# A change to a kernel

A Trainium2 kernel in raw Bass. Each change is traced through the code before it is run; then its result is given, and at the end why.

## The inputs

From the reference program:

~~~python
D_MODEL = 1024
BATCH = 1
SEQ = 256
DEPTH = 1
ROPE_THETA = 10000.0
NORM_EPS = 1e-6
Q_BLOCK = 128
MLA_HEADS = 8
MLA_NOPE_DIM = 64
MLA_ROPE_DIM = 32
MLA_QK_DIM = MLA_NOPE_DIM + MLA_ROPE_DIM
MLA_V_DIM = 64
MLA_Q_LORA = 768
MLA_KV_LORA = 256
MLA_WIDTH = MLA_HEADS * MLA_V_DIM
DIFF_HEADS = 4
DIFF_HEAD_DIM = 64
DIFF_V_DIM = 2 * DIFF_HEAD_DIM
DIFF_WIDTH = DIFF_HEADS * DIFF_V_DIM
N_BRANCHES = 2
IN_WIDTH = MLA_Q_LORA + MLA_KV_LORA + MLA_ROPE_DIM + 3 * DIFF_WIDTH + N_BRANCHES * D_MODEL
N_EXPERTS = 32
TOP_K = 4
D_EXPERT = D_MODEL
SWIGLU_ALPHA = 1.702
SWIGLU_LIMIT = 7.0
kernel_name = 'hybrid_mla_diffattn_gated_moe'
~~~

The reference program's inputs, by name, type and shape:

~~~text
x: float32 [1, 256, 1024]
attn_norm: float32 [1, 1024]
w_in: float32 [1, 1024, 4640]
mla_q_lat_norm: float32 [1, 768]
mla_kv_lat_norm: float32 [1, 256]
mla_w_uq: float32 [1, 768, 768]
mla_w_ukv: float32 [1, 256, 1024]
mla_q_norm: float32 [1, 96]
mla_k_norm: float32 [1, 96]
diff_q_norm: float32 [1, 64]
diff_k_norm: float32 [1, 64]
diff_lambda_q1: float32 [1, 64]
diff_lambda_k1: float32 [1, 64]
diff_lambda_q2: float32 [1, 64]
diff_lambda_k2: float32 [1, 64]
diff_subln: float32 [1, 128]
w_branch_mla: float32 [1, 512, 1024]
w_branch_diff: float32 [1, 512, 1024]
w_out: float32 [1, 1024, 1024]
ffn_norm: float32 [1, 1024]
w_router: float32 [1, 1024, 32]
b_router: float32 [1, 32]
w_mlp1: float32 [1, 32, 1024, 2048]
b_mlp1: float32 [1, 32, 2048]
w_mlp2: float32 [1, 32, 1024, 1024]
b_mlp2: float32 [1, 32, 1024]
~~~

## The kernel

This version passes the check below. Parts that the changes do not touch are left out, as marked.

~~~python
import math
from contextlib import ExitStack
import numpy as np
import concourse.bass as bass
from concourse import mybir
F32 = mybir.dt.float32
F32R = mybir.dt.float32r
I32 = mybir.dt.int32
ALU = mybir.AluOpType
ACT = mybir.ActivationFunctionType
AX = mybir.AxisListType
P = 128
SEQ, D = 256, 1024
NM = SEQ // P
KD = D // P
EPS = 1e-6
HA, NOPE, ROPE_A, VA = 8, 64, 32, 64
QK_A = NOPE + ROPE_A
Q_LORA, KV_LORA = 768, 256
KQ, KKV = Q_LORA // P, KV_LORA // P
HD, DD = 4, 64
SUB, DV = 2 * HD, 2 * DD
WA, WD = HA * VA, HD * DV
LAMBDA_INIT = 0.8 - 0.6 * math.exp(-0.3 * 0)
E, TOP_K, F = 32, 4, D
ALPHA, LIMIT = 1.702, 7.0
SLOTS = 64
ROUNDS = SEQ // SLOTS
PAIRS = E // 2
JOBS = ROUNDS * PAIRS
COLS = ROUNDS * E + 2
O_Q, O_KV = 0, Q_LORA
O_DQ = Q_LORA + KV_LORA + ROPE_A
O_DK, O_DV, O_GATE = O_DQ + WD, O_DQ + 2 * WD, O_DQ + 3 * WD
KVW = KV_LORA + ROPE_A
HALF = 512
RING, SLOT = 12, 2048
HEAD_RING = 8
BUFFERS = RING - 1 - HEAD_RING
HEAD_HOMES, HI_HOMES = (0, 1, 2, 3, 6, 7, 8, 9), (4, 5, 10)
DOUBLE, QUAD = 2 * SLOT, 4 * SLOT
EXTRA = 2
WIDE = RING // 2 + EXTRA
QUADS = WIDE // 2
ONCE = (46, 47, 59)
WIDE_FROM = 22
FRONT_PAIRS = 5
UP_HALVED = (6, 7)
# ... lines 49 to 55 stand in the diff
CYCLE = 2 * JOB_CHUNKS
FRONT, LAST = FRONT_PAIRS * JOB_CHUNKS, (PAIRS - FRONT_PAIRS) // 2
assert CYCLE % WIDE == 0 and ONCE[2] == FRONT - 1 and FRONT_PAIRS + 2 * LAST + 1 == PAIRS
BIG = 1e30
QKA_ORDER = (0, 4, 1, 5, 2, 6, 3, 7)
SENTINEL = 3e38
FAR = 1024.0
def head_chunks():
    out = []
    for c0, n in ((O_Q, Q_LORA // 2), (O_Q + Q_LORA // 2, Q_LORA // 2), (O_KV, KVW), (O_DQ, WD), (O_DK, WD)):
        out += [("w_in", k, KD // 2, c0, n) for k in (0, KD // 2)]
    out += [("w_uq", k, 2, 0, HA * QK_A) for k in range(0, KQ, 2)]
    out += [("w_ukv", 0, KKV, 0, HA * (NOPE + VA))]
    out += [("w_in", k, KD // 2, O_DV, WD) for k in (0, KD // 2)]
    for g in range(2 * D // HALF):
        out += [("w_in", k, KD // 2, O_GATE + g * HALF, HALF) for k in (0, KD // 2)]
    out += [("w_bd", 0, WD // P, h * HALF, HALF) for h in range(2)]
    out += [("w_ba", 0, WA // P, h * HALF, HALF) for h in range(2)]
    out += [("w_out", k, KD // 2, h * HALF, HALF) for h in range(2) for k in (0, KD // 2)]
    return out
HEAD = head_chunks()
NHEAD = len(HEAD)
FREE_AT = NHEAD - 6, NHEAD - 4, NHEAD - 3, NHEAD - 2, NHEAD, NHEAD
HALF_FREE = {3: NHEAD - 5, 4: NHEAD - 4, 5: NHEAD - 3, 6: NHEAD - 1}
SPLIT = [n for n, c in enumerate(HEAD) if c[0] not in ("w_uq", "w_ukv")]
def ring_place(n):
    return n - NHEAD - sum(c < n - NHEAD for c in ONCE)
def slot_of(n):
    if n - NHEAD in ONCE:
        return WIDE + ONCE.index(n - NHEAD)
    return ring_place(n) % WIDE
HALVED = [n for n in range(NHEAD, NHEAD + FRONT)
          if n - NHEAD not in ONCE and (slot_of(n) in HALF_FREE and ring_place(n) < WIDE or WIDE <= ring_place(n) < WIDE + 4)]
def in_quad(n):
    return WIDE_FROM <= n - NHEAD and n - NHEAD not in ONCE and (n ^ 1) - NHEAD not in ONCE
def transfers(s, end):
    return sum(2 if n in HALVED else 0 if in_quad(n) and n % 2 else 1 for n in range(NHEAD, end) if slot_of(n) == s)
def lap_of(n):
    return transfers(slot_of(n), n + 1)
QUAD_0 = (slot_of(NHEAD + FRONT - 2) // 2 + 1) % QUADS
assert NHEAD % 2 == 0 and all(slot_of(n) % 2 == n % 2 for n in range(NHEAD, NHEAD + FRONT - 1) if n - NHEAD not in ONCE)
def first_laps(s):
    return transfers(s, NHEAD + FRONT)
def quad_slot(at):
    return 2 * ((QUAD_0 + at) % QUADS)
def quad_lap(at):
    return first_laps(quad_slot(at)) + (QUAD_0 + at) // QUADS + (1 if (QUAD_0 + at) % QUADS >= QUAD_0 else 0)
def end_slot(c):
    return quad_slot(c // 2) + c % 2
SPLIT_AT = (JOB_CHUNKS + KD) // 2
def split_lap():
    return first_laps(quad_slot(SPLIT_AT) + 1) + 1
def end_lap(c):
    if c % 2 == 0:
        return quad_lap(c // 2) + JOB_CHUNKS // QUADS * LAST
    splits = LAST if end_slot(c) == quad_slot(SPLIT_AT) + 1 else 0
    return first_laps(end_slot(c)) + splits + sum(end_slot(i) == end_slot(c) for i in range(c + 1))
UP = [n for n, c in enumerate(HEAD) if c[0] in ("w_uq", "w_ukv")]
HEAD_AT = [P * sum(nk * cols for _, _, nk, _, cols in HEAD[:n]) for n in range(NHEAD)]
def chunk_index(matrix, k, c0):
    return next(n for n, (w, k0, nk, c, _) in enumerate(HEAD) if (w, c) == (matrix, c0) and k0 <= k < k0 + nk)
def build(nc, x, x_turned, g_turned, q_lat_norm, kv_lat_norm, b1, b2, head_w, expert_q, last_q, rows, out):
    ctx = ExitStack()
    with ctx:
        def sb(name, cols, dt=F32, parts=P):
            return ctx.enter_context(nc.sbuf_tensor(name, [parts, cols], dt))
        sems = {}
        def sem(name):
            if name not in sems:
                sems[name] = ctx.enter_context(nc.semaphore(name))
            return sems[name]
        with nc.sbuf_tensor("ring_s", [P, RING * SLOT], F32R) as ring_s, \
             nc.sbuf_tensor("feat_s", [P, KD * SEQ], F32R) as feat_s, \
# ... lines 129 to 133 left out
        feat_r = sb("feat_r", KD * SEQ)
# ... lines 135 to 141 left out
        qkT_r = sb("qkT_r", 2 * HA * SEQ)
# ... lines 143 to 146 left out
        partial = late_r[:, DOUBLE + 3 * HALF - SEQ:]
# ... lines 148 to 151 left out
        acc = v3(acc_r[:], NM)
# ... lines 153 to 183 left out
        ident, before, ones = sb("ident", P), sb("before", P), sb("ones", P)
# ... lines 185 to 203 left out
        weightT = sb("weightT", SEQ, parts=2 * E)
        fullest = sb("fullest", 2)
        fullest_i = sb("fullest_i", 1, I32)
# ... lines 207 to 214 left out
        def head_slot(n, cols=SLOT):
            s = HEAD_HOMES[n % HEAD_RING]
            return ring[:, s * SLOT:s * SLOT + cols]
# ... lines 218 to 222 left out
        def split_views(n):
            _, _, nk, _, cols = HEAD[n]
            lo = HEAD_HOMES[n % HEAD_RING] * SLOT
            lo = ring_s[:, lo:lo + nk * cols]
            if n == NHEAD - 2:
                return tok_s[:, 0:nk * cols], lo
            hi = HI_HOMES[(n if n < NHEAD - 2 else n - 2) % BUFFERS] * SLOT
            return ring_s[:, hi:hi + nk * cols], lo
# ... lines 231 to 246 left out
        def _(sp):
            for n, (_, _, nk, _, cols) in enumerate(HEAD):
                src = head_w[HEAD_AT[n]:HEAD_AT[n] + P * nk * cols].rearrange("(p n) -> p n", p=P)
                if n < 2:
                    for q in range(2):
                        c = slice(q * 2 * SEQ, (q + 1) * 2 * SEQ)
                        if n == 0:
                            sp.dma_start(tok_r[:, c], x_turned[:, c]).then_inc(sem(f"xT_landed{q}"), 16)
                        c = slice(q * 2 * cols, (q + 1) * 2 * cols)
                        sp.dma_start(head_slot(n, nk * cols)[:, c], src[:, c])\
                          .then_inc(head_landed[n] if q else sem(f"first_landed{n}"), 16)
                    if n == 0:
                        sp.dma_start(tok_r[:, 4 * SEQ:], x_turned[:, 4 * SEQ:]).then_inc(sem("xT_landed2"), 16)
                    continue
                if 4 <= n < 4 + NM:
                    sp.dma_start(acc[:, n - 4], x[(n - 4) * P:(n - 3) * P, :]).then_inc(sem(f"x_landed{n - 4}"), 16)
# ... lines 263 to 269 left out
                sp.dma_start(head_slot(n, nk * cols), src).then_inc(head_landed[n % HEAD_RING], 16)
            def load_half(n, a):
                pair, c = (n - NHEAD) // JOB_CHUNKS, (n - NHEAD) % JOB_CHUNKS
                part = slice(c % 2 * DOUBLE + a * SLOT, c % 2 * DOUBLE + (a + 1) * SLOT)
                sp.dma_start(slot(n)[:, a * SLOT:(a + 1) * SLOT], expert_q[pair, c // 2, :, part])\
                  .then_inc(landed[slot_of(n)], 16)
            firsts = [n for n in range(NHEAD, NHEAD + FRONT) if n - NHEAD not in ONCE]
            for n in firsts:
                place, s_ = ring_place(n), slot_of(n)
                if in_quad(n):
                    if n % 2 == 0:
                        pair, c = (n - NHEAD) // JOB_CHUNKS, (n - NHEAD) % JOB_CHUNKS
                        last = next(i for i in range(NHEAD, n) if i - NHEAD not in ONCE and ring_place(i) == place + 1 - WIDE)
                        sp.wait_ge(ring_used, last + 1)
                        home = pool_r[:, 0:QUAD] if s_ == 0 else ring[:, (s_ - EXTRA) * DOUBLE:(s_ - EXTRA) * DOUBLE + QUAD]
                        sp.dma_start(home, expert_q[pair, c // 2]).then_inc(landed[s_], 16)
                    continue
                if place >= WIDE:
                    before_n = next(i for i in range(NHEAD, n) if i - NHEAD not in ONCE and ring_place(i) == place - WIDE)
                    if n in HALVED:
                        sp.wait_ge(sem("half_used"), place - WIDE + 1)
                        load_half(n, 0)
                    sp.wait_ge(ring_used, before_n + 1)
                elif s_ == 0:
                    sp.wait_ge(sem("valued"), HD + HA // 2)
                elif s_ == 1:
                    sp.wait_ge(sem("qka_turned"), HA)
                    sp.wait_ge(sem("featT_ready"), 4)
                else:
                    if n in HALVED:
                        sp.wait_ge(ring_used, HALF_FREE[s_])
                        load_half(n, 0)
                    sp.wait_ge(ring_used, FREE_AT[s_ - EXTRA])
                if n in HALVED:
                    load_half(n, 1)
                else:
                    load_expert_chunk(sp, n, (n - NHEAD) % JOB_CHUNKS, (n - NHEAD) // JOB_CHUNKS)
            def load_pair(i, pair, cycle):
                for c in range(0, JOB_CHUNKS, 2):
                    at = (i * JOB_CHUNKS + c) // 2
                    sp.wait_ge(ring_used, CYCLE * cycle + NHEAD + FRONT + 2 * at + 1 - WIDE + 1)
                    if at == SPLIT_AT:
                        sp.dma_start(quad(at)[:, 0:DOUBLE], expert_q[pair, c // 2, :, 0:DOUBLE]).then_inc(landed[quad_slot(at)], 16)
                        sp.dma_start(quad(at)[:, DOUBLE:], expert_q[pair, c // 2, :, DOUBLE:]).then_inc(landed[quad_slot(at) + 1], 16)
                    else:
                        sp.dma_start(quad(at), expert_q[pair, c // 2]).then_inc(landed[quad_slot(at)], 16)
            with sp.Fori(0, LAST) as j:
                for i in range(2):
                    load_pair(i, FRONT_PAIRS + 2 * j + i, j)
            def end_home(c):
                return quad(c // 2)[:, c % 2 * DOUBLE:(c % 2 + 1) * DOUBLE]
            for c in range(KD):
                sp.wait_ge(ring_used, NHEAD + FRONT + CYCLE * LAST + c - WIDE + 1)
                at = c % 2 * DOUBLE
                if c in UP_HALVED:
                    sp.dma_start(end_home(c)[:, 0:SLOT], expert_q[PAIRS - 1, c // 2, :, at:at + SLOT])\
                      .then_inc(sem(f"up_landed{c}"), 16)
                    sp.dma_start(end_home(c)[:, SLOT:], expert_q[PAIRS - 1, c // 2, :, at + SLOT:at + DOUBLE])\
                      .then_inc(landed[end_slot(c)], 16)
                else:
                    sp.dma_start(end_home(c), expert_q[PAIRS - 1, c // 2, :, at:at + DOUBLE]).then_inc(landed[end_slot(c)], 16)
            for u, (q, part) in enumerate(UNITS):
                c = KD + u // 2
                home = end_home(c)[:, u % 2 * SLOT:(u % 2 + 1) * SLOT]
                if u % 2 == 0:
                    sp.wait_ge(ring_used, NHEAD + FRONT + CYCLE * LAST + c - WIDE + 1)
                if u < len(UNITS) - 1:
                    sp.dma_start(home, last_q[q, part]).then_inc(unit_landed[u], 16)
                else:
                    for a in range(2):
                        cols = slice(a * SLOT // 2, (a + 1) * SLOT // 2)
                        sp.dma_start(home[:, cols], last_q[q, part, :, cols]).then_inc(unit_landed[u + a], 16)
            sp.wait_ge(sem("counted"), 1)
            most = sp.value_load(fullest_i[0:1, 0:1], min_val=0, max_val=SEQ)
# ... lines 344 to 350 stand in the diff
                    sp.sem_inc(landed[end_slot(c)], 16)
                with sp.Fori(1, ROUNDS) as r:
                    with sp.If(most > r * SLOTS):
                        with sp.Fori(0, PAIRS // 2) as j:
                            load_pair(1, 2 * j, r * (PAIRS // 2) + j - (FRONT_PAIRS + 1) // 2)
                            load_pair(0, 2 * j + 1, r * (PAIRS // 2) + j - FRONT_PAIRS // 2)
                        sp.wait_ge(sem("rounds_added"), r)
                        for m in range(NM):
                            sp.dma_start(out[m * P:(m + 1) * P, :], acc[:, m]).then_inc(sem("stored"), 16)
                        sp.wait_ge(sem("stored"), 16 * STORES + 16 * NM * r)
                        sp.sem_inc(sem("round_steps"), 1)
        @block.gpsimd
        def _(pool):
            pool.memset(ones[:], 1.0).then_inc(sem("const_set"), 1)
            pool.memset(ident[:], 0.0).then_inc(sem("const_set"), 1)
            pool.memset(before[:], 1.0).then_inc(sem("const_set"), 1)
            pool.memset(mask, 0.0).then_inc(sem("const_set"), 1)
            pool.memset(eye[:], 0.0).then_inc(sem("const_set"), 1)
            pool.memset(eps[:], EPS).then_inc(sem("const_set"), 1)
            pool.memset(weight[:], 0.0).then_inc(sem("const_set"), 1)
            pool.memset(fold[:], 0.0).then_inc(sem("const_set"), 1)
            pool.wait_ge(sem("const_set"), 8)
            pool.affine_select(out=ident[:], in_=ident[:], compare_op=ALU.not_equal, fill=1.0, base=0,
                               pattern=[[-1, P]], channel_multiplier=1).then_inc(sem("ident_ready"), 1)
            for c in (0, 2 * P):
                pool.affine_select(out=mask[:, c:c + P], in_=mask[:, c:c + P], compare_op=ALU.is_ge, fill=-BIG,
                                   base=0, pattern=[[-1, P]], channel_multiplier=1).then_inc(sem("tables_ready"), 1)
            pool.affine_select(out=before[:], in_=before[:], compare_op=ALU.is_gt, fill=0.0, base=0,
                               pattern=[[1, P]], channel_multiplier=-1).then_inc(sem("tables_ready"), 1)
            for q in range(4):
                pool.affine_select(out=fold[:], in_=fold[:], compare_op=ALU.not_equal, fill=1.0, base=-E * q,
                                   pattern=[[-1, E]], channel_multiplier=1).then_inc(sem("const_set"), 1)
                pool.wait_ge(sem("const_set"), 9 + q)
            pool.tensor_copy(v3(eye[:, 0:ROUNDS * E], ROUNDS), fold[:].unsqueeze(1).broadcast_to([P, ROUNDS, E]))\
                .then_inc(sem("tables_ready"), 1)
            pool.iota(iota[:], pattern=[[1, SLOTS]], base=int(FAR), channel_multiplier=0,
                      allow_small_or_imprecise_dtypes=True).then_inc(sem("tables_ready"), 1)
            def gained_tables(out, gains, h, width, rot, tab0):
                half = rot // 2
                g1, g2 = (gains[:, (h + 1) * width - o:(h + 1) * width - o + half] for o in (rot, half))
                cos, sin = tab_v[:, :, tab0:tab0 + half], tab_v[:, :, tab0 + half:tab0 + rot]
                for j, (t, g) in enumerate(((cos, g1), (sin, g2), (cos, g2), (sin, g1))):
                    pool.tensor_tensor(out[:, :, h, j, :], t, g.unsqueeze(1).broadcast_to([P, NM, half]), ALU.mult)\
                        .then_inc(sem("tables_ready"), 1)
            pool.wait_ge(sem("small_landed"), 16)
            for h in range(2):
                gained_tables(rope_d, g_qkd, h, DD, DD, ROPE_A)
            for h in range(2):
                gained_tables(rope_a, g_qka, h, QK_A, ROPE_A, 0)
            pool.tensor_tensor(nope_gain, g_qka[:, 0:NOPE], g_qka[:, QK_A:QK_A + NOPE], ALU.mult)\
                .then_inc(sem("tables_ready"), 1)
            quarter = ROPE_A // 2
            def turned_parts(m):
                return [gate_r[:, m * D + i * 2 * HA * quarter:m * D + (i + 1) * 2 * HA * quarter] for i in range(4)]
            pool.wait_ge(sem("k_copied"), 6)
            pool.wait_ge(sem("unit_copied"), 22)
            pool.wait_ge(sem("qkd_ready"), 4 * NM)
            pool.wait_ge(sem("tables_ready"), TABLES)
            for m in range(NM):
                t4 = qka[:, m].rearrange("p (h n) d -> p h n d", h=2)
                x1, x2 = t4[:, :, :, NOPE:NOPE + quarter], t4[:, :, :, NOPE + quarter:]
                for j, (dst, x_) in enumerate(zip(turned_parts(m), (x1, x2, x2, x1))):
                    pool.tensor_tensor(dst.rearrange("p (h n d) -> p h n d", h=2, n=HA), x_,
                                       rope_a[:, m, :, j, :].unsqueeze(2).broadcast_to([P, 2, HA, quarter]), ALU.mult)\
                        .then_inc(sem("qka_rotated"), 1)
            for m in range(NM):
                pool.wait_ge(sem("qka_squared"), m + 1)
                pool.wait_ge(sem("qka_rotated"), 4 * m + 4)
                t4 = qka[:, m]
                a, b, c, d = (v3(t, 2 * HA) for t in turned_parts(m))
                pool.tensor_tensor(t4[:, :, NOPE:NOPE + quarter], a, b, ALU.subtract).then_inc(sem("qka_scaled"), 1)
                pool.tensor_tensor(t4[:, :, NOPE + quarter:], c, d, ALU.add).then_inc(sem("qka_scaled"), 1)
# ... lines 423 to 437 left out
        def _(pe):
            def turn(dst, src, rows=P):
                return pe.transpose(dst, src, ident[0:rows, 0:rows])
            def split_part(banks, n, ks, ms=range(NM)):
                name, k0, nk, _, cols = HEAD[n]
# ... lines 443 to 447 left out
                for m in ms:
                    for k in ks:
                        for left, right in ((0, hi), (0, lo), (1, hi)):
                            mm = pe.matmul(banks[m][:, 0:cols], featT[left][:, first + k, m * P:(m + 1) * P], right[:, k - k0, :],
# ... lines 452 to 471 left out
            def first_part(n, ks, hi_sem, hi_count, lo_sem, lo_count):
                banks, cols = unit(0), HEAD[n][4]
# ... lines 474 to 476 left out
                for left, right in ((0, hi), (1, hi), (0, lo)):
# ... lines 478 to 481 left out
                    for k in ks:
                        for m in range(NM):
                            mm = pe.matmul(banks[m][:, 0:cols], featT[left][:, k, m * P:(m + 1) * P],
# ... lines 485 to 578 left out
            def pair_values(i):
# ... lines 580 to 583 left out
                for kt, c in ((0, slice(0, SEQ)), (1, slice(P, SEQ))):
# ... lines 585 to 696 left out
            def h_turn(h, m):
                pe.wait_ge(sem("h_ready"), 2 * h + m + 1)
                for i in range(4):
                    k = 4 * h + i
                    mm = turn(bank[4 + 2 * h + m][:, i * P:(i + 1) * P], acc[:, m, k * P:(k + 1) * P])
# ... lines 702 to 732 left out
            def last_quarter(chunk, ks, a):
                pe.wait_ge(sem("lo_ready"), 2 * SPLIT.index(chunk))
                hi, lo = (v3(v, HEAD[chunk][2]) for v in split_views(chunk))
                cols = slice(a * HALF // 2, (a + 1) * HALF // 2)
                for k in ks:
                    for left, right in ((0, hi), (0, lo), (1, hi)):
                        mm = pe.matmul(bank[1 if a else 3][:, 0:HALF // 2], featT[left][:, k, P:], right[:, k - HEAD[chunk][1], cols],
# ... lines 740 to 750 left out
            part_logits(0, slice(0, SEQ))
# ... lines 752 to 763 left out
            for a in range(2):
                pe.wait_ge(sem("h_ready"), 4 + a)
                for i in range(2):
                    k = 4 + 2 * a + i
                    mm = turn(bank[7 - a][:, i * P:(i + 1) * P], acc[:, 1, k * P:(k + 1) * P])
                mm.then_inc(sem("t_turned"), 1)
            pe.wait_ge(sem("tT_copied"), 5)
            part_logits(1, slice(P, SEQ)).then_inc(sem("partials"), 1)
# ... lines 772 to 788 left out
            def weights_turn():
                pe.wait_ge(sem("placed"), NM + 2 * NM * (ROUNDS - 1) + 1)
                for m in range(NM):
                    mm = turn(bank[2][0:2 * E, SEQ + m * P:SEQ + (m + 1) * P], weight_v[:, m, 0:2 * E])
# ... lines 793 to 891 left out
                    for k in range(KD):
                        if first and f == 0:
                            if k in (1, 4):
                                first_gather(1, range(4, 6) if k == 1 else range(6, KD))
                            if k in (0, 2, 6):
                                pe.wait_ge(sem("xT_copied"), (0, 2, 6).index(k) + 1)
                        elif f == 0 and k % 4 == 0:
                            pe.wait_ge(sem("xT_copied"), 2 * j + k // 4 + 2)
                        c = (f * KD + k) // 2
                        if end and c in UP_HALVED and k % 2 == 0:
                            pe.wait_ge(sem(f"up_landed{c}"), 16)
                            two = end_block(c)
                        elif k % 2 == 0 or end and c in UP_HALVED:
                            two = pair_arrive(i, cycle, c, end)
                        w = two.rearrange("p (k e g n) -> p k e g n", k=2, e=2, g=2)[:, k % 2]
                        late = first
                        for g, b in enumerate((bank[2 * f], bank[2 * f + 1])):
                            for e in range(2):
                                mm = pe.matmul(b[e * SLOTS:(e + 1) * SLOTS, :], xT[:, k, e * SLOTS:(e + 1) * SLOTS],
                                               w[:, e, g, :], start=(late and k == 0), stop=(k == KD - 1),
                                               skip_group_check=True)
                        if k % 2:
                            mm.then_inc(ring_used, 1)
                        elif first and f == 0:
                            mm.then_inc(sem("half_used"), 1)
                        if late and k == (1 if f else 5):
                            pe.wait_ge(sem("b1_landed"), 16)
                            start_u(f, j, False)
                        if f == 1 and k == 5:
                            pe.wait_ge(sem("act_ready0"), j + 1)
                            turn_act(0)
                if end:
                    end_down(j)
                    return
                for c in range(4):
                    h = c // 2
                    if h == 0:
                        pe.wait_ge(sem(f"aT_copied{c}"), j + 1)
                    four = pair_arrive(i, cycle, 8 + c, again=not ahead)
                    w = four.rearrange("p (k e n) -> p k e n", k=4, e=2)
                    for q in range(4):
                        k = 4 * (c % 2) + q
                        for e in range(2):
                            mm = pe.matmul(bank[4 + h][e * SLOTS:(e + 1) * SLOTS, :],
                                           aT[k // 4][:, k % 4, e * SLOTS:(e + 1) * SLOTS], w[:, q, e, :],
                                           start=(k == 0), stop=(k == KD - 1), skip_group_check=True)
                        if c == 2 and q == 3:
                            mm.then_inc(ring_used, 1)
                            pe.wait_ge(sem("gatedT_copied"), j + 1)
                            if ahead:
                                pe.wait_ge(sem("xT_copied"), 2 * j + 5)
                            if second:
                                pe.wait_ge(sem("weightT_steps"), 2)
                            scatter(0, j, second)
                    if c != 2:
                        mm.then_inc(ring_used, 1)
                    if c == 0:
                        pe.wait_ge(sem("act_ready1"), j + 1)
                        turn_act(1)
                        gated_turn(j)
                        if first:
                            count_tokens()
                        if second:
                            weights_turn()
                        if ahead:
                            pe.wait_ge(sem("onehot_ready"), j + 2)
                            gather(0)
                if ahead:
                    pe.wait_ge(sem("acc_added"), 4 * j + 2)
                    start_u(0, j + 1)
                if first:
                    pe.wait_ge(sem("counted"), 1)
                scatter(1, j, second)
# ... lines 965 to 975 stand in the diff
                with pe.Fori(1, ROUNDS) as r:
                    with pe.If(most > r * SLOTS):
                        with pe.Fori(0, PAIRS // 2) as j:
                            pair(1, r * (PAIRS // 2) + j - (FRONT_PAIRS + 1) // 2, ahead=False)
                            pair(0, r * (PAIRS // 2) + j - FRONT_PAIRS // 2, ahead=False)
        @block.scalar
        def _(act):
            act.dma_start(g_col[:], g_turned).then_inc(sem("gain_landed"), 16)
            def x_hi(k):
                act.activation(featT[0][:, k], xT_raw[:, k], ACT.Copy, scale=g_col[:, k:k + 1]).then_inc(sem("x_hi"), 1)
            def x_square(m):
                act.wait_ge(sem(f"x_landed{m}"), 16)
                act.activation(qkd_r[:, m * D:(m + 1) * D], acc[:, m], ACT.Square, accum_out=ssq[:, m:m + 1])\
                   .then_inc(sem("x_squared"), 1)
            def chunk_hi(n, halves=1):
                if n:
                    act.wait_ge(head_landed[n % HEAD_RING], 16 * (n // HEAD_RING + 1))
                if n == NHEAD - 2:
                    act.wait_ge(sem("merged_turned"), 2 * NM)
                elif n >= BUFFERS:
                    act.wait_ge(ring_used, (n if n < NHEAD - 2 else n - 2 + BUFFERS) - BUFFERS + 1)
                _, _, nk, _, cols = HEAD[n]
                for a in range(halves):
                    c = slice(a * nk * cols // halves, (a + 1) * nk * cols // halves)
                    ins = act.copy(split_views(n)[0][:, c], head_slot(n, nk * cols)[:, c])
                    if a == halves - 1:
                        ins.then_inc(sem("hi_ready"), 1)
                    else:
                        ins.then_inc(sem("first_hi"), 1)
            def split_hi(i, halves=1):
                chunk_hi(SPLIT[i], halves)
            act.wait_ge(sem("const_set"), 8)
            act.activation(ssq[:, 63:64], eps[:], ACT.Copy)
            act.wait_ge(sem("gain_landed"), 16)
            hi, raw = split_views(0)[0], head_slot(0, HEAD[0][2] * HEAD[0][4])
            def first_hi(k):
                c = slice(k * HEAD[0][4], (k + 1) * HEAD[0][4])
                act.copy(hi[:, c], raw[:, c]).then_inc(sem("first_hi"), 1)
            def second_hi(q):
                c = slice(q * 2 * HEAD[1][4], (q + 1) * 2 * HEAD[1][4])
                act.copy(split_views(1)[0][:, c], head_slot(1, HEAD[1][2] * HEAD[1][4])[:, c])\
                   .then_inc(sem("hi_ready" if q else "first_hi"), 1)
            for q in range(2):
                act.wait_ge(sem(f"xT_landed{q}"), 16)
                x_hi(2 * q)
                x_hi(2 * q + 1)
                act.wait_ge(head_landed[0] if q else sem("first_landed0"), 16)
                first_hi(2 * q)
                first_hi(2 * q + 1)
            act.wait_ge(sem("xT_landed2"), 16)
            x_hi(4)
            x_hi(5)
            act.wait_ge(sem("first_landed1"), 16)
            second_hi(0)
            x_hi(6)
            x_hi(7)
            act.wait_ge(head_landed[1], 16)
            second_hi(1)
            split_hi(2, 2)
            split_hi(3)
            x_square(0)
            x_square(1)
            split_hi(4)
            act.wait_ge(sem("x_squared"), NM)
            act.activation(ssq[:, 0:NM], ssq[:, 0:NM], ACT.Sqrt, bias=eps[:], scale=1.0 / D).then_inc(sem("x_norm_steps"), 1)
            act.wait_ge(sem("x_norm_steps"), 2)
            def project_copy(u, m, dst, n):
                act.activation(dst, bank[2 * (u % 4) + m][:, 0:n], ACT.Copy, scale=rstd[:, m:m + 1])\
                   .then_inc(sem("unit_copied"), 1)
            for u, c0 in enumerate((O_Q, O_Q + Q_LORA // 2, O_KV)):
                if u:
                    split_hi(2 * u + 3)
                act.wait_ge(ring_used, chunk_index("w_in", 4, c0) + 1)
# ... lines 1049 to 1256 left out
            def last_square(a):
                act.wait_ge(sem("h_ready"), 4 + a)
                act.wait_ge(sem("h_squared"), 3 + a)
                act.activation(spare[:, NM * P:NM * P + HALF // 2], acc[:, 1, HALF + a * HALF // 2:HALF + (a + 1) * HALF // 2],
                               ACT.Square, accum_out=ssq[:, 53:54] if a else ssq[:, 60:61]).then_inc(sem("h_squared"), 1)
            def h_square(h, m):
# ... lines 1263 to 1265 left out
                act.activation(spare[:, NM * P:NM * P + HALF], acc[:, m, h * HALF:(h + 1) * HALF],
# ... lines 1267 to 1272 left out
            def t_scale(m):
# ... lines 1274 to 1276 left out
                act.activation(t_sb[:, m], acc[:, m], ACT.Copy, scale=rstd[:, 54 + m:55 + m]).then_inc(sem("t_scaled"), 1)
# ... lines 1278 to 1294 left out
            def pair(j, first=False, second=False, end=False):
# ... lines 1296 to 1306 left out
                act.copy(gatedT, bank[2][:, 0:SEQ]).then_inc(sem("gatedT_copied"), 1)
                if second:
                    act.copy(weightT[:], bank[2][0:2 * E, SEQ:]).then_inc(sem("weightT_steps"), 1)
# ... lines 1310 to 1328 left out
            most = act.value_load(fullest_i[0:1, 0:1], min_val=0, max_val=SEQ)
            with act.If(most > SLOTS):
                act.sem_inc(sem("y_copied0"), 1)
                with act.Fori(1, ROUNDS) as r:
                    with act.If(most > r * SLOTS):
# ... lines 1334 to 1336 left out
        def _(dve):
# ... lines 1338 to 1344 left out
            def split_lo(i, halves=(0, 1)):
                n = SPLIT[i]
                _, _, nk, _, cols = HEAD[n]
# ... lines 1348 to 1352 left out
                for a in halves:
                    c = slice(a * nk * cols // 2, (a + 1) * nk * cols // 2)
                    tt(lo[:, c], head_slot(n, nk * cols)[:, c], hi[:, c], ALU.subtract).then_inc(sem("lo_ready"), 1)
# ... lines 1356 to 1395 left out
            def up_lo(i):
                n = UP[i]
                _, _, nk, _, cols = HEAD[n]
                hi, lo = split_views(n)
                dve.wait_ge(sem("hi_ready"), n)
                tt(lo, head_slot(n, nk * cols), hi, ALU.subtract).then_inc(sem("up_ready"), 1)
# ... lines 1402 to 1485 left out
            def pair_out(i):
                dve.wait_ge(sem("valued"), HD + i + 1)
                dve.tensor_copy(o_aT[:, i, :], bank[4 + i % 2][:, 0:SEQ]).then_inc(sem("headed"), 1)
# ... lines 1489 to 1594 left out
            def h_add(h, m):
                c = slice(h * HALF, (h + 1) * HALF)
                tt(acc[:, m, c], bank[2 * h + m][:], acc[:, m, c], ALU.add).then_inc(sem("h_ready"), 1)
# ... lines 1598 to 1645 left out
            for a in range(2):
# ... lines 1647 to 1651 left out
                tt(acc[:, 1, c], bank[1 if a else 3][:, 0:HALF // 2], acc[:, 1, c], ALU.add).then_inc(sem("h_ready"), 1)
# ... lines 1653 to 1664 left out
            for m in range(NM):
                dve.wait_ge(sem("router_exped"), m + 1)
                link(tt(expd_v[:, m], expd_v[:, m], chosen_v[:, m], ALU.mult))
                link(dve.tensor_reduce(gsum[:, m:m + 1], expd_v[:, m], AX.X, ALU.add))
                link(dve.reciprocal(grec[:, m:m + 1], gsum[:, m:m + 1]))
                ts(weight_v[:, m, 0:E], expd_v[:, m], grec[:, m:m + 1], None, ALU.mult).then_inc(sem("weights_ready"), 1)
            def onehots(j):
                for m in range(NM):
                    ins = tt(onehot[:, m], iota_b, spread(place_v[:, m, bass.ds(2 * j, 2)]), ALU.is_equal)
                return ins
            def picks(j):
                return dve.tensor_copy(pick, spread(eye[:, bass.ds(2 * j, 2)]))
            def pair(j, first=False, ahead=True, again=False, end=False):
                if again:
                    xT_copy(j, 6)
                dve.wait_ge(sem("onehot_ready"), j + 1)
                if first:
                    dve.wait_ge(sem("weights_ready"), NM)
                else:
                    dve.wait_ge(sem("gated_turned"), j)
                for m in range(NM):
                    ins = tt(gated[:, m], onehot[:, m], spread(weight_v[:, m, bass.ds(2 * j, 2)]), ALU.mult)
                ins.then_inc(sem("gated_ready"), 1)
                dve.wait_ge(sem("gathered"), 2 * j + 3)
                dve.wait_ge(sem("gated_ready"), j + 1)
                onehots(j + 1).then_inc(sem("onehot_ready"), 1)
                for f in range(2):
                    dve.wait_ge(ring_used, JOB_CHUNKS * j + NHEAD + KD // 2 * (f + 1))
                    if f == 1:
                        dve.wait_ge(sem("act_turned0"), j + 1)
                    elif not first:
                        dve.wait_ge(sem("act_turned1"), j)
                    ts(glu, bank[2 * f][:], LIMIT, None, ALU.min).then_inc(sem(f"glu_ready{f}"), 1)
                    ts(lin, bank[2 * f + 1][:], LIMIT, -LIMIT, ALU.min, ALU.max).then_inc(sem(f"lin_ready{f}"), 1)
                    dve.wait_ge(sem(f"glu_ready{f}"), j + 1)
                    dve.wait_ge(sem(f"lin_ready{f}"), 2 * j + 1)
                    stt(lin, lin, 1.0, glu, ALU.add, ALU.mult).then_inc(sem(f"lin_ready{f}"), 1)
                    dve.wait_ge(sem(f"lin_ready{f}"), 2 * j + 2)
                    dve.wait_ge(sem(f"sig_ready{f}"), j + 1)
                    tt(act_out, lin, sig, ALU.mult).then_inc(sem(f"act_ready{f}"), 1)
                picks(j + 1).then_inc(sem("pick_ready"), 1)
                if first:
                    dve.wait_ge(sem("counts"), 1)
                    link(dve.tensor_reduce(fullest[:, 0:1], bank[3][:, 0:E], AX.X, ALU.max))
                    dve.tensor_copy(fullest_i[:], fullest[:, 0:1]).then_inc(sem("counted"), 1)
                if ahead:
                    xT_copy(j + 1, 0)
                if end:
                    for q in range(4):
                        for m in range(NM):
                            dve.wait_ge(sem("quarter_scattered"), NM * q + m + 1)
                            a = acc[:, m, q * QUARTER:(q + 1) * QUARTER]
                            tt(a, bank[SCATTER_BANKS[q][m]][:, 0:QUARTER], a, ALU.add).then_inc(sem("quarter_added"), 1)
                    return
                for i in range(2 * NM):
                    h, m = i // NM, i % NM
                    if i == 2:
                        dve.wait_ge(ring_used, JOB_CHUNKS * j + NHEAD + JOB_CHUNKS)
                        dve.tensor_copy(y_sb[:, HALF:], bank[5][:]).then_inc(sem("y_copied1"), 1)
                    dve.wait_ge(sem("scattered"), 4 * j + i + 1)
                    a = acc[:, m, h * HALF:(h + 1) * HALF]
                    tt(a, bank[i][:], a, ALU.add).then_inc(sem("acc_added"), 1)
            pair(0, first=True)
            dve.memset(place_v[:, :, ROUNDS * E:], 0.0).then_inc(sem("placed"), 1)
            for m in range(NM):
                for r in range(1, ROUNDS):
                    ts(place_v[:, m, r * E:(r + 1) * E], place_v[:, m, 0:E], -float(SLOTS * r), None, ALU.add)\
                        .then_inc(sem("placed"), 1)
                    dve.tensor_copy(weight_v[:, m, r * E:(r + 1) * E], weight_v[:, m, 0:E]).then_inc(sem("placed"), 1)
            dve.wait_ge(sem("placed"), NM + 2 * NM * (ROUNDS - 1) + 1)
            with dve.Fori(1, PAIRS - 1) as j:
                pair(j)
            pair(PAIRS - 1, ahead=False, end=True)
# ... lines 1738 to 1743 stand in the diff
                    with dve.If(most > r * SLOTS):
                        dve.wait_ge(sem("stored"), 16 * STORES + 16 * NM * (r - 1))
                        dve.sem_inc(sem("round_steps"), 1)
                        with dve.Fori(0, PAIRS) as p_:
                            pair(r * PAIRS + p_, ahead=False, again=True)
                        dve.wait_ge(sem("acc_added"), 4 * PAIRS * (r + 1))
                        dve.sem_inc(sem("rounds_added"), 1)
TABLES = 5 + 17
ROW_PARTS = (NM * (ROPE_A + DD), 2 * DD, 2 * QK_A, 4 * DD, DV, E, KD * E, KD)
def rope_tables():
    cols = []
    for dim in (ROPE_A, DD):
        inv = (1.0 / (np.float32(10000.0) ** (np.arange(0, dim, 2, dtype=np.float32) / np.float32(dim)))).astype(np.float32)
        ang = np.arange(SEQ, dtype=np.float32)[:, None] * inv[None, :]
        cols += [np.cos(ang).astype(np.float32), np.sin(ang).astype(np.float32)]
    tabs = np.concatenate(cols, axis=1)
    return np.ascontiguousarray(tabs.reshape(NM, P, -1).transpose(1, 0, 2).reshape(P, -1))
def head_weights(by_name):
    parts = []
    for name, k0, nk, c0, cols in HEAD:
        block = by_name[name][k0 * P:(k0 + nk) * P, c0:c0 + cols]
        parts.append(block.reshape(nk, P, cols).transpose(1, 0, 2).reshape(-1))
    return np.concatenate(parts)
def expert_weights(w1, w2):
    up = w1.reshape(PAIRS, 2, KD, P, 2, 2, HALF).transpose(0, 5, 2, 3, 1, 4, 6).reshape(PAIRS, 2 * KD, P, SLOT)
    down = w2.reshape(PAIRS, 2, 2, 4, P, 2, HALF).transpose(0, 5, 2, 4, 3, 1, 6).reshape(PAIRS, 4, P, DOUBLE)
    up = up.reshape(PAIRS, KD, 2, P, SLOT).transpose(0, 1, 3, 2, 4).reshape(PAIRS, KD, P, DOUBLE)
    both = np.concatenate([up, down], axis=1)
    quads = both.reshape(PAIRS, JOB_CHUNKS // 2, 2, P, DOUBLE).transpose(0, 1, 3, 2, 4)
    return quads.reshape(PAIRS, JOB_CHUNKS // 2, P, QUAD)
def last_down(w2):
    blocks = w2[-2:].reshape(2, 2, 4, P, 4, QUARTER).transpose(4, 1, 3, 2, 0, 5)
    return np.ascontiguousarray(blocks).reshape(4, 2, P, SLOT)
def row_params(a):
    rows = np.concatenate([a["diff_q_norm"], a["diff_k_norm"], a["mla_q_norm"], a["mla_k_norm"], a["diff_lambda_q1"],
                           a["diff_lambda_q2"], a["diff_lambda_k1"], a["diff_lambda_k2"], a["diff_subln"], a["b_router"]])
    w_rt = a["w_router"].reshape(KD, P, E).transpose(1, 0, 2).reshape(P, KD * E)
    g_ffn = a["ffn_norm"].reshape(KD, P).T
    return np.ascontiguousarray(np.concatenate([rope_tables(), np.broadcast_to(rows, (P, rows.size)), w_rt, g_ffn], axis=1))
def kernel(**inputs):
    import concourse.bacc as _bacc
    from concourse.bass_utils import run_bass_kernel_spmd as _run
    nc = _bacc.Bacc("TRN2", target_bir_lowering=False, num_devices=1, dynamic_dma_scratch_size=1024)
    a = {name: np.ascontiguousarray(value)[0] for name, value in inputs.items()}
    laid = {"x": a["x"],
            "x_turned": np.ascontiguousarray(a["x"].reshape(SEQ, KD, P).transpose(2, 1, 0)).reshape(P, KD * SEQ),
            "g_turned": np.ascontiguousarray(np.concatenate([a["attn_norm"], a["diff_subln"]]).reshape(KD + 1, P).T)}
    laid |= {name: a[name] for name in ("mla_q_lat_norm", "mla_kv_lat_norm", "b_mlp1", "b_mlp2")}
    laid["head_w"] = head_weights({"w_in": a["w_in"], "w_uq": a["mla_w_uq"], "w_ukv": a["mla_w_ukv"],
                                   "w_bd": a["w_branch_diff"], "w_ba": a["w_branch_mla"], "w_out": a["w_out"]})
    laid["expert_q"] = expert_weights(a["w_mlp1"], a["w_mlp2"])
    laid["last_q"] = last_down(a["w_mlp2"])
    laid["b_mlp1"] = np.ascontiguousarray(a["b_mlp1"].reshape(E, 4, HALF).transpose(1, 0, 2)).reshape(4 * E, HALF)
    laid["b_mlp2"] = np.ascontiguousarray(a["b_mlp2"].reshape(E, 2, 2, HALF // 2).transpose(2, 1, 0, 3)).reshape(2, 2 * E, HALF // 2)
    laid["rows"] = row_params(a)
    arrays = {f"in_{name}": value for name, value in laid.items()}
    args = [nc.dram_tensor(f"in_{name}", value.shape, F32, kind="ExternalInput").ap() for name, value in laid.items()]
    out = nc.dram_tensor("out_h", [SEQ, D], F32, kind="ExternalOutput").ap()
    build(nc, *args, out)
    r = _run(nc, [arrays], core_ids=[0])
    return r.results[0]["out_h"].reshape(1, SEQ, D)
~~~

## The check

Each version is built for the chip and then run in the instruction-level simulator with its race detector on. The run must end, and the outputs must be finite and agree with the reference within bounds. A version can fail by a data race, a semaphore race, a deadlock, NaN or inf, wrong values, a read of memory that it has not written, or a refusal by the build. The simulator fills memory that was never written with NaN and refuses most reads of bytes that still belong to an earlier tile.

## Change 1, to the kernel above

~~~diff
--- before.py
+++ after.py
@@ -49,7 +49,7 @@
 QUARTER = HALF // 2
 UNITS = ((0, 0), (1, 0), (0, 1), (1, 1), (2, 0), (2, 1), (3, 0), (3, 1))
 Y_BANKS, SCATTER_BANKS = (4, 5, 6, 7), ((0, 1), (2, 3), (0, 1), (4, 5))
-STORES = 6
+EARLY_STORES, STORES = 4, 2
 WARM = 11
 FIRST_PARTS, FIRST_BANKS = (range(2), range(2, 6), range(6, KD)), (6, 7, 5)
 JOB_CHUNKS = 3 * KD // 2
@@ -344,7 +344,9 @@
             for q, cols in ((1, slice(0, HALF)), (2, slice(HALF, HALF + QUARTER)), (3, slice(HALF + QUARTER, D))):
                 for m in range(NM):
                     sp.wait_ge(sem("quarter_added"), NM * q + m + 1)
-                    sp.dma_start(out[m * P:(m + 1) * P, cols], acc[:, m, cols]).then_inc(sem("stored"), 16)
+                    sp.dma_start(out[m * P:(m + 1) * P, cols], acc[:, m, cols])\
+                      .then_inc(sem("stored" if q == 3 else "early_stored"), 16)
+            sp.wait_ge(sem("early_stored"), 16 * EARLY_STORES)
             sp.wait_ge(sem("stored"), 16 * STORES)
             with sp.If(most > SLOTS):
                 for c in range(KD, JOB_CHUNKS, 2):
@@ -965,11 +967,12 @@
             pair(0, None, first=True)
             for i in range(1, FRONT_PAIRS):
                 pair(i, None, second=(i == FRONT_PAIRS - 1))
+            most = pe.value_load(fullest_i[0:1, 0:1], min_val=0, max_val=SEQ)
             with pe.Fori(0, LAST) as j:
                 pair(0, j)
                 pair(1, j)
             pair(0, LAST, ahead=False, end=True)
-            most = pe.value_load(fullest_i[0:1, 0:1], min_val=0, max_val=SEQ)
+            pe.wait_ge(sem("early_stored"), 16 * EARLY_STORES)
             with pe.If(most > SLOTS):
                 pe.sem_inc(sem("scattered"), 2 * NM)
                 pe.wait_ge(sem("quarter_added"), 4 * NM)
@@ -1738,6 +1741,7 @@
             dve.wait_ge(sem("quarter_added"), 4 * NM)
             most = dve.value_load(fullest_i[0:1, 0:1], min_val=0, max_val=SEQ)
             with dve.If(most > SLOTS):
+                dve.wait_ge(sem("early_stored"), 16 * EARLY_STORES)
                 dve.sem_inc(sem("acc_added"), 2 * NM)
                 dve.sem_inc(sem("y_copied1"), 1)
                 with dve.Fori(1, ROUNDS) as r:
~~~

### Trace

1. The hunks.
   - Constants: `STORES = 6` becomes `EARLY_STORES, STORES = 4, 2`.
   - SP tail: the stores of `acc` quarters to `out` increment `early_stored` for q = 1, 2 and `stored` for q = 3. A wait on `early_stored` at 64 is added, and the wait on `stored` becomes 32.
   - PE: `value_load` of `fullest_i` moves from after the last pair to before the `LAST` loop. A wait on `early_stored` at 64 is added before the `If`, outside it.
   - DVE: the same wait is added as the first instruction inside its `If`.

2. Counts on the SP queue. The loop has q in (1, 2, 3) and m in (0, 1), so six DMAs. For q = 1 and q = 2 there are 2 × 2 = 4, each adding 16 to `early_stored`: 64 = 16 × `EARLY_STORES`. For q = 3 there are 2, giving 32 = 16 × `STORES`. Each first wait asks for the full total of its semaphore, so no subset of the DMAs can meet it. The Trainium skill's DMA page says an intermediate value does not tell which bytes have landed, and that only the full count does. Both waits use full counts, which closes this.

3. Could later increments of `stored` confuse a wait? In the overflow rounds SP waits on `16 * STORES + 16 * NM * r`: for r = 1, 32 + 32 = 64; for r = 3, 128. Two stores per round add 32, and each round's stores follow `sp.wait_ge(sem("rounds_added"), r)`. DVE waits on `16 * STORES + 16 * NM * (r - 1)`: 32 at r = 1, 64 at r = 2, 96 at r = 3. These are the totals before that round's stores. DVE raises `rounds_added` only after its own wait, so round r's increments cannot help to meet DVE's wait for round r. `early_stored` gets no increment after its four. No ambiguity is found.

4. Does DVE still wait for all six reads of `acc` before rewriting it? Columns 0 to 767 belong to the early stores. The DVE `If` now begins with `dve.wait_ge(sem("early_stored"), 16 * EARLY_STORES)`, and the `stored` wait precedes `pair(r * PAIRS + p_, ...)`. The pair's `tt(a, bank[i][:], a, ALU.add)` therefore follows both waits. SP also waits for both before issuing the round's writes to `out`, so writes to the same DRAM rows are ordered. The suspicion of a lost write-after-read edge closes on that added DVE line.

5. The moved PE load: is `fullest_i` written before it? DVE writes it in `pair(0, first=True)` with `dve.tensor_copy(fullest_i[:], fullest[:, 0:1]).then_inc(sem("counted"), 1)`. PE runs `pair(0, None, first=True)`, whose end has `if first: pe.wait_ge(sem("counted"), 1)` before `scatter(1, j, second)`. The moved load comes after pairs 0 to 4 on PE, thus after that wait. The only printed write of `fullest_i` is under `if first`, so the value cannot change between the new place and the old. The early read is ordered and returns the same count.

6. Does the loaded value survive the loop? `most` is now live across `with pe.Fori(0, LAST) as j` (LAST = (16 − 5) // 2 = 5) and pair 15. The language gives a register as a value through `snap()`; nothing printed rewrites this one. The same value is already read inside `with pe.Fori(1, ROUNDS) as r`, with a nested loop, so it must survive back edges there too. One further live value beside a single loop index gives no visible shortage.

7. Can the new PE wait hang? It needs four SP stores, whose last gate is `quarter_added` ≥ 2·2 + 1 + 1 = 6. DVE produces counts 1 to 8 in the `end` branch, gated by `quarter_scattered`, which concerns PE scatters of the last pair. PE issues `pair(0, LAST, ahead=False, end=True)` before the wait, so DVE's additions need nothing later from PE. SP's own `most` load waits on `counted`, long since met. The body of `end_down` is left out, but the call stands before the wait. SP's stores are unconditional, so the wait is met also when `most <= SLOTS`. No cycle is found.

8. Inside the overflow branch, DVE waits for early stores before `sem_inc(sem("acc_added"), 2 * NM)`. SP's path to those stores depends only on `quarter_added`, already 8 by DVE's earlier wait. PE's own `sem_inc` merely comes later. No cycle arises here.

9. New name: `sem("early_stored")` is created by the lazy helper, first in the SP block, and shared through `sems`. It takes one more hardware semaphore; the total cannot be formed with parts left out. No tensor grows and no operand changes engine.

10. Weighing: the riskiest access is the DVE rewrite of `acc` columns 0 to 767 against the early stores, closed by the added DVE wait of 64. The moved load is closed by PE's `counted` wait in pair 0. No fault remains in the printed lines; only the unseen semaphore total leaves a small doubt. The forecast is that the version passes.

Verdict before the run: it passes the check (chance of passing: 93 in 100).

### Result

The version passed the check.

## Why change 1 passed

A near version failed with a semaphore race:

~~~text
SemaphoreRace: PE (I-3241) waits for semaphore $138 stored >= 64, which can be met by SP (I-373) (incremented it to 16), SP (I-375) (incremented it to 32), SP (I-377) (incremented it to 48), SP (I-379) (incremented it to 64) and also by SP (I-377) (incremented it to 48), SP (I-379) (incremented it to 64), SP (I-381) (incremented it to 80), SP (I-383) (incremented it to 96): on hardware the wait may pass after either.
~~~

From that version to this one:

~~~diff
--- before.py
+++ after.py
@@ -50,5 +50,5 @@
 UNITS = ((0, 0), (1, 0), (0, 1), (1, 1), (2, 0), (2, 1), (3, 0), (3, 1))
 Y_BANKS, SCATTER_BANKS = (4, 5, 6, 7), ((0, 1), (2, 3), (0, 1), (4, 5))
-STORES = 6
+EARLY_STORES, STORES = 4, 2
 WARM = 11
 FIRST_PARTS, FIRST_BANKS = (range(2), range(2, 6), range(6, KD)), (6, 7, 5)
@@ -345,5 +345,7 @@
                 for m in range(NM):
                     sp.wait_ge(sem("quarter_added"), NM * q + m + 1)
-                    sp.dma_start(out[m * P:(m + 1) * P, cols], acc[:, m, cols]).then_inc(sem("stored"), 16)
+                    sp.dma_start(out[m * P:(m + 1) * P, cols], acc[:, m, cols])\
+                      .then_inc(sem("stored" if q == 3 else "early_stored"), 16)
+            sp.wait_ge(sem("early_stored"), 16 * EARLY_STORES)
             sp.wait_ge(sem("stored"), 16 * STORES)
             with sp.If(most > SLOTS):
@@ -971,5 +973,5 @@
                 pair(1, j)
             pair(0, LAST, ahead=False, end=True)
-            pe.wait_ge(sem("stored"), 16 * (STORES - NM))
+            pe.wait_ge(sem("early_stored"), 16 * EARLY_STORES)
             with pe.If(most > SLOTS):
                 pe.sem_inc(sem("scattered"), 2 * NM)
@@ -1740,4 +1742,5 @@
             most = dve.value_load(fullest_i[0:1, 0:1], min_val=0, max_val=SEQ)
             with dve.If(most > SLOTS):
+                dve.wait_ge(sem("early_stored"), 16 * EARLY_STORES)
                 dve.sem_inc(sem("acc_added"), 2 * NM)
                 dve.sem_inc(sem("y_copied1"), 1)
~~~

The easiest place to break was PE's new wait for the first four output stores. All six stores leave the SP queue one after another, and DMA completion is not ordered by issue. In the near version all six raised `stored`, and PE waited with `pe.wait_ge(sem("stored"), 16 * (STORES - NM))`, which is 16 × (6 − 2) = 64. The message shows that 64 could be met by I-373, I-375, I-377 and I-379, or with counts from I-377, I-379, I-381 and I-383 reaching 96, so PE could pass before an early store had landed.

The rule, from the message and from the Trainium skill's DMA page: a partial total on a semaphore shared by DMAs in flight does not identify which transfers finished.

In the passing version `.then_inc(sem("stored" if q == 3 else "early_stored"), 16)` gives the four q = 1 and q = 2 stores their own semaphore. The wait for 64 is then its full total, 4 × 16, and the last two stores give `stored` its full 32. `dve.wait_ge(sem("early_stored"), 16 * EARLY_STORES)` keeps DVE's rewrite of `acc` behind the early stores, and SP waits on both semaphores before the rounds.

On a chip. No chip run of this version is shown, and a pass in the simulator leaves that open.

The trace in hindsight. The forecast was right. Step 2 decided it: each wait after the six stores asks for the full total of its own semaphore, 64 and 32. Step 4 checked that DVE's rewrite of columns 0 to 767, whose stores `stored` at 32 does not count, follows the early stores. The pass settles, for the simulator, the doubts of steps 6 and 9: the value loaded before the loop and the extra semaphore were accepted by the build. Step 7 rested partly on the body of `end_down`, which is left out. The printed text does not show whether the run entered the overflow branch, so steps 3, 4 and 8 rest on the code alone there.

To carry over. When an engine must wait for only some of the DMAs in flight on one queue, check that those DMAs have a semaphore of their own and that the wait asks for their full total, or that every increment the wait does not count is ordered after the wait or after the increments it counts. Then check that every consumer that relied on the old combined total is ordered after both parts.
